# A change to a kernel

A Trainium2 kernel in Tile for eight cores. Each change is traced through the code before it is run; then its result is given, and at the end why.

## The inputs

From the reference program:

~~~python
D_MODEL = 1024
BATCH = 1
SEQ = 512
DEPTH = 1
RET_HEADS = 8
RET_DK = 64
RET_DV = 128
DN_HEADS = 8
DN_DK = 128
DN_DV = 128
CHUNK = 128
SHORT_CONV = 4
FFN_CONV = 3
D_FF = 2816
ROPE_BASE = 10000.0
EPS = 1e-6
GN_EPS = 1e-5
RET_QK = RET_HEADS * RET_DK
RET_V = RET_HEADS * RET_DV
DN_QK = DN_HEADS * DN_DK
DN_V = DN_HEADS * DN_DV
SPLITS = (RET_QK, RET_QK, RET_V, RET_V, DN_QK, DN_QK, DN_V, DN_V, DN_HEADS, DN_HEADS, D_MODEL, D_MODEL)
D_IN = sum(SPLITS)
DN_CONV_CH = 2 * DN_QK + DN_V
kernel_name = "retention_gated_deltanet_convffn_hybrid"
_drawn_inputs = setup_float32
def setup_float32(seed: int = 0) -> dict:
    key = jax.random.key(0)
    ks = jax.random.split(key, 20)
    f32 = jnp.float32
    nrm = lambda k, shape, s: jax.random.normal(k, shape, f32) * s
    dt = jnp.exp(jax.random.uniform(ks[6], (DEPTH, DN_HEADS), f32, np.log(1e-3), np.log(1e-1)))
    return {
        "x": jax.random.normal(ks[0], (BATCH, SEQ, D_MODEL), f32),
        "g_mix": 1.0 + nrm(ks[1], (DEPTH, D_MODEL), 0.05),
        "w_in": nrm(ks[2], (DEPTH, D_MODEL, D_IN), D_MODEL ** -0.5),
        "ret_norm_g": 1.0 + nrm(ks[3], (DEPTH, RET_V), 0.05),
        "dn_conv_w": nrm(ks[4], (DEPTH, SHORT_CONV, DN_CONV_CH), SHORT_CONV ** -0.5),
        "dn_a_log": jnp.log(jax.random.uniform(ks[5], (DEPTH, DN_HEADS), f32, 1.0, 16.0)),
        "dn_dt_bias": dt + jnp.log(-jnp.expm1(-dt)),
        "dn_norm_g": 1.0 + nrm(ks[7], (DEPTH, DN_DV), 0.05),
        "w_ret_br": nrm(ks[8], (DEPTH, RET_V, D_MODEL), RET_V ** -0.5),
        "w_dn_br": nrm(ks[9], (DEPTH, DN_V, D_MODEL), DN_V ** -0.5),
        "w_o": nrm(ks[10], (DEPTH, D_MODEL, D_MODEL), D_MODEL ** -0.5),
        "g_ffn": 1.0 + nrm(ks[11], (DEPTH, D_MODEL), 0.05),
        "w_up": nrm(ks[12], (DEPTH, D_MODEL, 2 * D_FF), D_MODEL ** -0.5),
        "ffn_conv_w": nrm(ks[13], (DEPTH, FFN_CONV, 2 * D_FF), FFN_CONV ** -0.5),
        "ffn_conv_b": nrm(ks[14], (DEPTH, 2 * D_FF), 0.01),
        "w_down": nrm(ks[15], (DEPTH, D_FF, D_MODEL), D_FF ** -0.5),
        "g_final": 1.0 + nrm(ks[16], (D_MODEL,), 0.05),
    }
def setup_float32(seed=0):
    import zlib
    import numpy as np
    out = dict(_drawn_inputs(seed))
    spreads = {}
    factors = {'ret_norm_g': 3.634, 'dn_norm_g': 3.374, 'ffn_conv_b': 8.0}
    for name, (base, spread) in spreads.items():
        noise = np.random.default_rng([zlib.crc32(name.encode()), seed]).standard_normal(out[name].shape)
        drawn = base * np.exp(spread * noise) if base else spread * noise
        out[name] = __import__('jax').numpy.asarray(drawn.astype(out[name].dtype))
    for name, factor in factors.items():
        out[name] = (out[name] * factor).astype(out[name].dtype)
    return out
def setup_inputs():
    return {k: jnp.asarray(v).astype(jnp.bfloat16) for k, v in setup_float32(0).items()}
~~~

## The kernel

This version passes the check below. Parts that the changes do not touch are left out, as marked.

~~~python
import numpy as np
import ml_dtypes
import concourse.bass as bass
from concourse import mybir
BF = mybir.dt.bfloat16
F32 = mybir.dt.float32
ACTF = mybir.ActivationFunctionType
ALU = mybir.AluOpType
NPB = ml_dtypes.bfloat16
T = 512
D = 1024
C = 128
NCH = 4
EPS = 1e-6
GN_EPS = 1e-5
FF = 2816
FFC = FF // 8
FTILES = [(0, 128), (128, 128), (256, 96)]
GROUPS = [list(range(8))]
def input_shard_spec():
    return {"w_down": (None, ("core_a", "core_b", "hbm"), None)}
def _consts():
    i = np.arange(128)
    ident = np.eye(128)
# ... lines 25 to 35 left out
    def blk(s):
        return i // s
# ... lines 38 to 60 left out
        tabs.append(np.concatenate([c2, s2, dm, zeta, cd], axis=1))
    return np.stack(tabs).reshape(8 * 128, -1).astype(np.float32)
HT_W = 512 * 2 + 128 + 2
def kernel(tc, ins, outs):
    nc = tc.nc
    V, S, P, PE, SY = nc.vector, nc.scalar, nc.gpsimd, nc.tensor, nc.sync
# ... lines 67 to 73 left out
    with tc.sbuf_pool(name="sb", bufs=1) as sb, tc.psum_pool(name="ps", bufs=5) as psp, tc.psum_pool(name="psf", bufs=3) as psf, tc.manual_schedule(engines={mybir.EngineType.PE, mybir.EngineType.Activation}):
        def ps(name, shape=(128, 512), dt=F32):
            return psp.tile(list(shape), dt, name=name, tag="ps")
        def pf_(name, shape=(128, 512), dt=F32):
            return psf.tile(list(shape), dt, name=name, tag="psf")
        def t_(name, shape, dt=BF, tag=None):
            return sb.tile(list(shape), dt, name=name, tag=tag or name)
        xs = t_("xs", [128, 4, D])
        wt = {}
# ... lines 83 to 95 left out
        w_o = t_("w_o", [128, 8, D])
        w_up = t_("w_up", [128, 8, 2 * FFC])
        w_dw = t_("w_dw", [128, 3, D])
        def win(off, width):
            return w_in[:, bass.ds(pid * width + off, width)].rearrange("(k p) c -> p k c", p=128)
        xr = x.rearrange("(t p) d -> p t d", p=128)
        S.preload_act_table_set("natural_log_exp_and_others")
        S.dma_start(out=rowG[:], in_=ins["g_mix"][0].rearrange("(k p) -> k p", p=128))
        S.dma_start(out=cb[:, 0:256], in_=cb_d[:, 0:256])
        for t in range(4):
            SY.dma_start(out=xs[:, t, :], in_=xr[:, t, :])
        P.dma_start(out=rowC[:], in_=ins["dn_conv_w"][0].rearrange("k (j h c) -> k j h c", j=3, h=8)[:, :, bass.ds(pid_g, 1), :])
        P.dma_start(out=sc2[:, 0:1], in_=ins["dn_a_log"][0:1, bass.ds(pid_g, 1)].broadcast_to([128, 1]))
        P.dma_start(out=sc2[:, 1:2], in_=ins["dn_dt_bias"][0:1, bass.ds(pid_g, 1)].broadcast_to([128, 1]))
# ... lines 110 to 115 left out
        P.dma_start(out=rowB[0:1, :], in_=ins["ret_norm_g"][0:1, bass.ds(pid_g * 128, 128)])
        P.dma_start(out=rowB[1:2, :], in_=ins["dn_norm_g"][0:1, :])
        P.dma_start(out=rowB[2:10, :], in_=ins["g_ffn"][0].rearrange("(k p) -> k p", p=128))
        P.dma_start(out=rowB[10:18, :], in_=ins["g_final"].rearrange("(k p) -> k p", p=128))
# ... lines 120 to 131 left out
        for hf in range(2):
# ... lines 133 to 139 left out
        ident, onesb, tri, tri_after, mUi, mUs, mLs, mBD, mO0, mO1, mO2, _s0, _s1 = (cb[:, 128 * n:128 * n + 128] for n in range(13))
# ... lines 141 to 143 left out
        for e in (EPS, EPS * 128.0, GN_EPS):
            epst[e] = t_(f"eps{len(epst)}", [128, 1], F32)
            V.memset(epst[e][:], e)
        def rsq(dst, src, tmp, scale, eps):
            S.activation(tmp, src, ACTF.Ln, scale=scale, bias=epst[eps][0:tmp.shape[0]])
            S.activation(dst, tmp, ACTF.Exp, scale=-0.5)
        def load_lnexp():
            S.preload_act_table_set("natural_log_exp_and_others")
        def load_silu():
            S.preload_act_table_set("silu_and_others")
        def b4(m):
            return m.unsqueeze(1).broadcast_to([128, 4, 128])
        def c4(tl):
            return tl.rearrange("p (c i) -> p c i", c=4)
# ... lines 158 to 162 left out
        r_d = t_("r_d", [128, 8, 64])
        def a2a(cc, dst, src, k):
            inc = cc.remote_dma_broadcast_einops(dst, src, remote_sem=cc.sems[k], rearrange="R p S f -> S p R f")
            cc.wait_inc(cc.sems[k], inc, acquire=[dst])
        with tc.collective(replica_groups=GROUPS, shared_outs=[r_g[0][:], r_g[1][:], r_r[:], r_d[:]], sems=4) as cc:
            uT = t_("uT", [128, 8, T])
            xn = t_("xn", [128, 4, D])
            ss = [t_(f"ss{t}", [128, 1], F32) for t in range(4)]
            rs = [t_(f"rs{t}", [128, 1], F32) for t in range(4)]
            parG = t_("parG", [128, 8], F32)
            parC = t_("parC", [128, 12], F32)
            wz = t_("wz", [128, T])
            V.memset(wz[:], 0.0)
            def warm(n):
                p = pf_("warm")
                for _ in range(n):
                    PE.matmul(p[:], wz[:, 0:128], wz[:], start=True, stop=True)
            warm(12)
            def sumsq(t):
                jk = sb.tile([128, D], BF, name="jk", tag=f"jk{t % 2}")
                if t % 2 == 0:
                    S.activation(jk[:], xs[:, t, :], ACTF.Square, accum_out=ss[t][:])
                else:
                    V.scalar_tensor_tensor(jk[:], xs[:, t, :], 1.0, xs[:, t, :], ALU.mult, ALU.mult, accum_out=ss[t][:])
            def xnorm(t):
                rsq(rs[t][:], ss[t][:], rs[t][:], 1.0 / D, EPS)
                V.tensor_scalar(xn[:, t, :], xs[:, t, :], rs[t][:], None, ALU.mult)
            sumsq(0)
            xnorm(0)
            sumsq(1)
            sumsq(2)
            xnorm(1)
            xnorm(2)
            sumsq(3)
            xnorm(3)
            pp = pf_("pp", [128, 8], BF)
            PE.transpose(pp[:], rowG[:], ident[0:8, 0:8])
            V.tensor_copy(parG[:], pp[:])
            for h in range(2):
                for k4 in range(2):
                    pt = ps("pt", [128, 4, 256], BF)
                    for tt in range(2):
                        for kk in range(4):
                            k = 4 * k4 + kk
                            PE.transpose(pt[:, kk, tt * 128:(tt + 1) * 128], xn[:, 2 * h + tt, k * 128:(k + 1) * 128], ident)
                    for kk in range(4):
                        k = 4 * k4 + kk
                        dst = uT[:, k, h * 256:(h + 1) * 256]
                        if k4 == 1:
                            S.activation(dst, pt[:, kk, :], ACTF.Copy, scale=parG[:, k:k + 1])
                        else:
                            V.tensor_scalar(dst, pt[:, kk, :], parG[:, k:k + 1], None, ALU.mult)
            def projT(w, name, pool=ps):
                p = pool(name)
                for k in range(8):
                    PE.matmul(p[:], w(k), uT[:, k, :], start=(k == 0), stop=(k == 7))
                return p
            pzz = pf_("pzz", [128, 2, 4])
            for c in range(4):
                for k in range(8):
                    PE.matmul(pzz[:, :, c], uT[:, k, c * 128:(c + 1) * 128], wba[:, k, :], start=(k == 0), stop=(k == 7))
            p_dk = projT(lambda k: wt["dk"][:, k, :], "pj")
            ppc = pf_("ppc", [128, 12], BF)
            PE.transpose(ppc[:], rowC[:], ident[0:12, 0:12])
            p_dq = projT(lambda k: wt["dq"][:, k, :], "pj")
            nea = t_("nea", [128, 1], F32)
            S.activation(nea[:], sc2[:, 0:1], ACTF.Exp)
            zc = t_("zc", [128, 2, 4], F32)
            dtb = t_("dtb", [128, 1], F32)
            V.tensor_copy(dtb[:], sc2[:, 1:2])
            V.tensor_scalar(zc[:, 0, :], pzz[:, 0, :], dtb[:], None, ALU.add)
            V.tensor_copy(zc[:, 1, :], pzz[:, 1, :])
            za = t_("zabs", [128, 2, 4], F32)
            S.activation(za[:], zc[:], ACTF.Abs)
            S.activation(za[:], za[:], ACTF.Exp, scale=-1.0)
            S.activation(za[:], za[:], ACTF.Ln, bias=1.0)
            gl = t_("gl", [128, 2, 4], F32)
            V.scalar_tensor_tensor(gl[:, 0, :], zc[:, 0, :], 0.0, za[:, 0, :], ALU.max, ALU.add)
            V.tensor_scalar(gl[:, 0, :], gl[:, 0, :], nea[:], -1.0, ALU.mult, ALU.mult)
            V.scalar_tensor_tensor(gl[:, 1, :], zc[:, 1, :], 0.0, za[:, 1, :], ALU.min, ALU.subtract)
            hl = t_("hl", [128, 2, 2, 4])
            nhl = t_("nhl", [128, 2, 2, 4])
            V.tensor_copy(hl[:, 0], gl[:])
            V.tensor_tensor(hl[:, 1], gl[:], hl[:, 0], ALU.subtract)
            V.tensor_scalar(nhl[:], hl[:], -1.0, None, ALU.mult)
            V.tensor_copy(parC[:], ppc[:])
            xp = {}
            y = {}
            def cs(c):
                return slice(c * 128, (c + 1) * 128)
            def conv_in(n, p, copy):
                xp[n] = t_("xp_" + n, [128, 3 + T])
                P.memset(xp[n][:, 0:3], 0.0)
                copy(xp[n][:, 3:], p[:])
            dgs = {}
            for j, n in ((1, "dk"), (0, "dq"), (2, "dv")):
                for k in range(4):
                    dgs[n, k] = t_(f"dg_{n}{k}", [128, 128])
                    P.tensor_scalar(dgs[n, k][:], ident, parC[:, 3 * k + j:3 * k + j + 1], None, ALU.mult)
            def g_conv(n, pool=ps):
                pcv = pool("pcv")
                for k in range(4):
                    PE.matmul(pcv[:], dgs[n, k][:], xp[n][:, k:k + T], start=(k == 0), stop=(k == 3))
                    yield .263
                y[n] = t_("y_" + n, [128, T])
                S.activation(y[n][:], pcv[:], ACTF.Silu)
            def run(g):
                for _ in g:
                    pass
            conv_in("dk", p_dk, S.copy)
            conv_in("dq", p_dq, V.tensor_copy)
            load_silu()
            run(g_conv("dk"))
            run(g_conv("dq"))
            load_lnexp()
            def rowc(p, s, w, c, rhs, **kw):
                PE.matmul(p[:, cs(c)], hl[:, s, w, c:c + 1].broadcast_to([128, 128]), rhs, **kw)
            pc = pf_("pc", [128, 5, 4])
            for s in range(2):
                PE.matmul(pc[:, 4, :], tri, nhl[:, s, 0, :], start=(s == 0), stop=(s == 1))
            for s in range(2):
                PE.matmul(pc[:, 0, :], tri_after, hl[:, s, 0, :], start=(s == 0), stop=(s == 1))
            for s in range(2):
                PE.matmul(pc[:, 1, :], tri, hl[:, s, 0, :], start=(s == 0), stop=False)
                PE.matmul(pc[:, 1, :], ident, hl[:, s, 1, :], start=False, stop=(s == 1))
            for s in range(2):
                PE.matmul(pc[:, 2, :], ident, hl[:, s, 1, :], start=(s == 0), stop=(s == 1))
            for s in range(2):
                PE.matmul(pc[:, 3, :], onesb, hl[:, s, 0, :], start=(s == 0), stop=(s == 1))
            pcs = t_("pcs", [128, 5, 4], F32)
            V.tensor_copy(pcs[:], pc[:])
            def decay(p, dst, mask):
                for c in range(4):
                    V.scalar_tensor_tensor(dst[:, cs(c)], p[:, cs(c)], pcs[:, 4, c:c + 1], mask, ALU.add, ALU.add)
                S.activation(dst[:], dst[:], ACTF.Exp)
            pGb = pf_("pGb")
# ... lines 299 to 304 left out
            def l2_sum(n, ones):
                sq = t_("sq_" + n, [128, T], tag="sq" + n)
                V.tensor_tensor(sq[:], y[n][:], y[n][:], ALU.mult)
                p = ps("pl2")
                PE.matmul(p[:], ones, sq[:], start=True, stop=True)
                return p
            def l2_fin(n, p, eps):
                e = t_("e_" + n, [128, T], F32, tag={"dk": "jk1", "dq": "jk0"}[n])
                r = t_("r_" + n, [128, T])
                rsq(r[:], p[:], e[:], 1.0, eps)
                V.tensor_tensor(y[n][:], y[n][:], r[:], ALU.mult)
                return y[n]
# ... lines 317 to 325 left out
            conv_in("dv", p_dv, S.copy)
            def tp4(src, pool=ps):
                p = pool("ptp", [128, 4, 128], BF)
                for c in range(4):
                    PE.transpose(p[:, c, :], src[:, c * 128:(c + 1) * 128], ident)
                return p
            def bc(col):
                return col.unsqueeze(2).broadcast_to([128, 4, 128])
            R = {}
            parB = t_("parB", [128, 18], F32)
            def g_mm(p, w):
                for k in range(8):
                    PE.matmul(p[:], wt[w][:, k, :], uT[:, k, :], start=(k == 0), stop=(k == 7))
                    yield .263
            def f_par():
                pp = pf_("ppB", [128, 18], BF)
                PE.transpose(pp[:], rowB[:], ident[0:18, 0:18])
                V.tensor_copy(parB[:], pp[:])
                yield .1
            def f_rqk():
                p = pf_("prq")
                yield from g_mm(p, "rqk")
                R["tc"] = t_("tc", [128, T])
                R["ts"] = t_("ts", [128, T])
                V.tensor_tensor(R["tc"][:], p[:], ht[:, 0:512], ALU.mult)
                V.tensor_tensor(R["ts"][:], p[:], ht[:, 512:1024], ALU.mult)
            def f_rot(n, h, eng):
                p = pf_("prot", [64, T])
                PE.matmul(p[:], sel[:, 2 * h, :], R["tc"][:], start=True, stop=False)
                yield .263
                PE.matmul(p[:], sel[:, 2 * h + 1, :], R["ts"][:], start=False, stop=True)
                yield .263
                R[n] = t_(n, [64, T])
                eng(R[n][:], p[:])
            def f_decay():
                p = pf_("pG")
                for c in range(4):
                    for s in range(2):
                        rowc(p, s, 0, c, tri, start=(s == 0), stop=(s == 1))
                    yield .13
                R["eG"] = t_("eG", [128, T], F32)
                S.activation(R["eG"][:], p[:], ACTF.Exp)
                R["LT"] = t_("LT", [128, T], F32)
                decay(p, R["LT"], mUi)
            def f_rv():
                p = pf_("prv", [128, 4, 128])
                for t in range(4):
                    for k in range(8):
                        PE.matmul(p[:, t, :], uT[:, k, t * 128:(t + 1) * 128], wt["rv"][:, k, :], start=(k == 0), stop=(k == 7))
                        yield .066
                mu = t_("mu", [128, 4], F32)
                V.reduce_sum(mu[:], p[:], axis=mybir.AxisListType.X)
                V.tensor_scalar(mu[:], mu[:], 1.0 / 128, None, ALU.mult)
                R["rv"] = t_("rv", [128, 4, 128])
                V.tensor_tensor(R["rv"][:], p[:], bc(mu[:]), ALU.subtract)
            def f_kz():
                p = pf_("pkz", [128, 4, 64], BF)
                for c in range(4):
                    PE.transpose(p[:, c, :], R["rk"][:, cs(c)], ident[0:64, 0:64])
                    yield .06
                R["kz"] = t_("kz", [128, 4, 64])
                S.activation(R["kz"][:], p[:], ACTF.Copy, scale=ht[:, 1152:1153])
            def f_sc():
                p = pf_("psc")
                for c in range(4):
                    PE.matmul(p[:, cs(c)], R["rk"][:, cs(c)], R["rq"][:, cs(c)], start=True, stop=True)
                    yield .066
                R["sc"] = t_("sc", [128, T])
                V.tensor_tensor(c4(R["sc"][:]), c4(p[:]), b4(ht[:, 1024:1152]), ALU.mult)
            def f_st():
                p = pf_("pSr", [64, 3, 128])
                Sr = [None]
                for c in range(3):
                    PE.matmul(p[:, c, :], R["kz"][:, c, :], R["rv"][:, c, :], start=True, stop=True)
                    yield .066
                for c in range(3):
                    s = t_(f"Sr{c}", [64, 128])
                    if c == 0:
                        V.tensor_copy(s[:], p[:, 0, :])
                    else:
                        V.scalar_tensor_tensor(s[:], Sr[c][:], ht[0:64, 1153:1154], p[:, c, :], ALU.mult, ALU.add)
                    Sr.append(s)
                R["Sr"] = Sr
            def f_pr():
                p = pf_("pr")
                for c in range(4):
                    PE.matmul(p[:, cs(c)], R["rv"][:, c, :], R["sc"][:, cs(c)], start=True, stop=(c == 0))
                    if c:
                        PE.matmul(p[:, cs(c)], R["Sr"][c][:], R["rq"][:, cs(c)], start=False, stop=True)
                    yield .13
                R["pr"] = p
            def f_gate(n, g):
                p = pf_("pz")
                yield from g_mm(p, n)
                R[n] = t_("zs_" + n, [128, T])
                S.activation(R[n][:], p[:], ACTF.Silu)
            def finish(p, zg, g, eps, dst, name, pool):
                sq = t_("fsq_" + name, [128, T], tag={"r": "sqdk", "d": "sqdq"}[name])
                S.activation(sq[:], p[:], ACTF.Square)
                pn = pool("pn")
                PE.matmul(pn[:], onesb, sq[:], start=True, stop=True)
                yield .263
                r = t_("fr_" + name, [128, T], F32, tag={"r": "w_dk", "d": "w_dq"}[name])
                m = t_("fm_" + name, [128, T])
                V.scalar_tensor_tensor(m[:], p[:], parB[:, g:g + 1], zg[:], ALU.mult, ALU.mult)
                rsq(r[:], pn[:], r[:], 1.0 / 128, eps)
                V.tensor_tensor(dst, m[:], r[:], ALU.mult)
            def f_ret():
                yield from finish(R["pr"], R["rg"], 0, GN_EPS, s_r[:].rearrange("p s i -> p (s i)"), "r", pf_)
                a2a(cc, r_r[:], s_r[:], 1)
            def f_gr():
                p = pf_("pgr")
                yield from g_mm(p, "gr")
                S.activation(s_g[0][:], p[:].rearrange("p (s i) -> p s i", s=8), ACTF.Tanh, scale=0.5)
                a2a(cc, r_g[0][:], s_g[0][:], 0)
            def f_gd():
                p = pf_("pgd")
                yield from g_mm(p, "gd")
                V.tensor_copy(s_g[1][:], p[:].rearrange("p (s i) -> p s i", s=8))
                a2a(cc, r_g[1][:], s_g[1][:], 3)
            def f_do(f):
                f()
                yield 0.0
            fills = [f_par(), f_rqk(), f_rot("rq", 0, S.copy), f_decay(), f_do(load_silu), g_conv("dv", pf_), f_gate("dz", 1), f_gate("rg", 0), f_gr(),
                     f_do(load_lnexp), f_rot("rk", 1, V.tensor_copy), f_rv(), f_kz(), f_sc(), f_st(), f_pr(), f_ret(), f_gd()]
            debt = [0.0]
            def F(budget):
                debt[0] += budget
                while fills and debt[0] > 0:
                    try:
                        debt[0] -= next(fills[0])
                    except StopIteration:
                        fills.pop(0)
            F(0.5)
            pg = ps("pg")
            for c in range(4):
                PE.matmul(pg[:, cs(c)], kT[:, cs(c)], kT[:, cs(c)], start=True, stop=True)
            AT = t_("AT", [128, T])
            Ad = t_("Ad", [128, T])
            AdT = t_("AdT", [128, T])
            V.tensor_tensor(AT[:], pg[:], LTb[:], ALU.mult)
            V.tensor_tensor(c4(AdT[:]), c4(AT[:]), b4(mBD), ALU.mult)
            F(1.0)
            pad = tp4(AdT)
            S.copy(c4(Ad[:]), pad[:])
            X1 = t_("X1", [128, T])
            V.tensor_tensor(c4(X1[:]), b4(ident), c4(AdT[:]), ALU.subtract)
            AO = []
            for l in range(3):
                a = t_(f"AO{l}", [128, T])
                P.tensor_tensor(c4(a[:]), c4(AT[:]), b4(mOff[l]), ALU.mult)
                AO.append(a)
            F(0.8)
            evn = [0]
            def ev(dst, p):
                evn[0] += 1
                if evn[0] % 2:
                    V.tensor_copy(dst, p)
                else:
                    S.copy(dst, p)
            def mm4(l, r):
                p = ps("ms")
                for c in range(4):
                    PE.matmul(p[:, cs(c)], l[:, cs(c)], r[:, cs(c)], start=True, stop=True)
                return p
            pairs = {}
            def out_tile(name):
                key = name[1:].rstrip("T") if name[0] != "A" else name.rstrip("T")
                tag = {"A2": "w_dk", "A4": "w_dq", "2": "w_dv", "4": "jk0", "8": "jk1"}.get(key)
                if tag:
                    if key not in pairs:
                        pairs[key] = t_("pair" + key, [128, 2, T], tag=tag)
                    return pairs[key][:, int(name[0] == "X" or name[-1] == "T"), :]
                return t_(name, [128, T])[:]
            def mmc(name, l, r, add=None, eng=None):
                p = mm4(l, r)
                o = out_tile(name)
                if add is None:
                    (eng or S.copy)(o, p[:])
                else:
                    V.tensor_tensor(o, p[:], add, ALU.add)
                return o
            T1 = t_("T1", [128, T])
            V.tensor_tensor(c4(T1[:]), b4(ident), c4(Ad[:]), ALU.subtract)
            X1, T1 = X1[:], T1[:]
            A2 = mmc("A2", AdT, Ad)
            A2T = mmc("A2T", Ad, AdT, eng=V.tensor_copy)
            F(1.1)
            A4 = mmc("A4", A2T, A2)
            X2 = mmc("X2", A2, X1, X1)
            A4T = mmc("A4T", A2, A2T)
            T2 = mmc("T2", X1, A2, T1)
            F(1.1)
            kn = tp4(kT)
            vk = t_("vk", [128, 4, 256])
            kdec = t_("kdec", [128, 4, 128])
            X4 = mmc("X4", A4, X2, X2)
            A8 = mmc("A8", A4T, A4)
            T4 = mmc("T4", X2, A4, T2)
            F(1.1)
            V.tensor_tensor(vk[:, :, 128:256], kn[:], bc(cols[:, 1, :]), ALU.mult)
            V.tensor_tensor(kdec[:], kn[:], bc(cols[:, 0, :]), ALU.mult)
            Tm = mmc("T8", X4, A8, T4)
            Xm = mmc("X8", A8, X4, X4)
            F(1.1)
            for l in range(3):
                p = mm4(AO[l], Tm)
                W = t_(f"W{l}", [128, T], tag=("xp_dk", "xp_dq", "W2")[l])
                V.tensor_tensor(c4(W[:]), b4(ident), c4(p[:]), ALU.subtract)
                F(1.1)
                if l < 2:
                    Tm2 = mmc(f"Tm{l}", Xm, W)
                    Xn = mmc(f"Xm{l}", W, Xm, eng=V.tensor_copy if l < 2 else None)
                    Tm = Tm2
                else:
                    Xn = mmc(f"Xm{l}", W, Xm, eng=V.tensor_copy if l < 2 else None)
                if l == 0:
                    vn = tp4(y["dv"])
                    V.tensor_tensor(vk[:, :, 0:128], vn[:], bc(cols[:, 2, :]), ALU.mult)
                if l == 1:
                    pa = ps("pa")
                    for c in range(4):
                        PE.matmul(pa[:, cs(c)], kT[:, cs(c)], qT[:, cs(c)], start=True, stop=True)
                    at = t_("at", [128, T])
                    V.tensor_tensor(at[:], pa[:], R["LT"][:], ALU.mult)
                    qd = t_("qd", [128, T])
                    V.tensor_tensor(qd[:], qT[:], R["eG"][:], ALU.mult)
                F(1.1)
                Xm = Xn
            uw = t_("uw", [128, 4, 256])
            for c2 in range(2):
                p = ps("puw", [128, 2, 256])
                for cc_ in range(2):
                    c = 2 * c2 + cc_
                    PE.matmul(p[:, cc_, :], Xm[:, cs(c)], vk[:, c, :], start=True, stop=True)
                (S.copy, V.tensor_copy)[c2](uw[:, 2 * c2:2 * c2 + 2, :], p[:])
            F(0.9)
            pM = ps("pM")
            pQ = ps("pQ")
            for c in range(1, 3):
                PE.matmul(pM[:, cs(c)], uw[:, c, 128:256], kdec[:, c, :], start=True, stop=True)
            for c in range(1, 4):
                PE.matmul(pQ[:, cs(c)], uw[:, c, 128:256], at[:, cs(c)], start=True, stop=True)
            QW = t_("QW", [128, T])
            MT = t_("MT", [128, 3, 128])
            for c in range(1, 3):
                V.scalar_tensor_tensor(MT[:, c, :], ident, cols[:, 3, c:c + 1], pM[:, cs(c)], ALU.mult, ALU.subtract)
            F(0.3)
            St = [None]
            for c in range(3):
                p = ps("pS", [128, 128])
                PE.matmul(p[:], kdec[:, c, :], uw[:, c, 0:128], start=True, stop=(c == 0))
                if c:
                    PE.matmul(p[:], MT[:, c, :], St[c][:], start=False, stop=True)
                s = t_(f"St{c}", [128, 128])
                S.copy(s[:], p[:])
                St.append(s)
                if c == 0:
                    V.tensor_tensor(QW[:, 128:], qd[:, 128:], pQ[:, 128:], ALU.subtract)
            po = ps("po")
            for c in range(4):
                PE.matmul(po[:, cs(c)], uw[:, c, 0:128], at[:, cs(c)], start=True, stop=(c == 0))
# ... lines 588 to 600 left out
        def tokmm(name, w, rhs):
            p = ps(name, [128, 8, 64])
            for d in range(8):
                for k in range(8):
                    PE.matmul(p[:, d, :], w[:, k, d * 128:(d + 1) * 128], rhs[:, k, :], start=(k == 0), stop=(k == 7))
            return p
# ... lines 607 to 609 left out
        yr = tokmm("yr", w_ret, r_r)
        V.scalar_tensor_tensor(m1[:], r_g[0][:], 1.0, yr[:], ALU.add, ALU.mult)
        load_silu()
        S.activation(thd[:], r_g[1][:], ACTF.Tanh, scale=0.5)
        load_lnexp()
        with tc.collective(replica_groups=GROUPS, shared_outs=[r_u[:], r_y[0][:], r_y[1][:], r_y[2][:], r_oa[:], r_ob[:]], sems=7) as cc:
            pf = pf_("pf", [128, 3, 8], BF)
            for i, (o, n) in enumerate(FTILES):
                PE.transpose(pf[0:n, i, :], frows[:, o:o + n], ident[0:8, 0:8])
            fpar = t_("fpar", [128, 3, 8], F32)
            V.tensor_copy(fpar[:, 0:2, :], pf[:, 0:2, :])
            V.tensor_copy(fpar[0:96, 2, :], pf[0:96, 2, :])
            dgf = []
            for hf in range(2):
                for k in range(3):
                    dg = t_(f"dgf{hf}{k}", [96, 96], tag=f"dg_{('dk', 'dq')[hf]}{k}")
                    P.tensor_scalar(dg[:], ident[0:96, 0:96], fpar[0:96, 2, 3 * hf + k:3 * hf + k + 1], None, ALU.mult)
                    dgf.append(dg)
            pxo = pf_("pxo", [128, 8, 64], BF)
            for k in range(8):
                PE.transpose(pxo[:, k, :], xo[:, k * 128:(k + 1) * 128], ident[0:64, 0:64])
            xoT = t_("xoT", [128, 8, 64], F32, tag="eG")
            S.copy(xoT[:], pxo[:])
            ph = pf_("ph", [128, 8, 64])
            def wo(src, k0, first, last):
                for d in range(8):
                    for k in range(k0, k0 + 4):
                        PE.matmul(ph[:, d, :], w_o[:, k, d * 128:(d + 1) * 128], src[:, k, :], start=(first and d == 0 and k == k0), stop=(last and d == 7 and k == k0 + 3))
            wo(m1, 0, True, False)
            wo(m1, 4, False, False)
            yd = tokmm("yd", w_dn, r_d)
            for hf in range(2):
                sl = slice(4 * hf, 4 * hf + 4)
                V.scalar_tensor_tensor(m2[:, sl], thd[:, sl], 1.0, yd[:, sl], ALU.add, ALU.mult)
                wo(m2, 4 * hf, False, hf == 1)
            hT = t_("hT", [128, 8, 64], F32, tag="tmpA")
            V.scalar_tensor_tensor(hT[:], ph[:], 0.5, xoT[:], ALU.mult, ALU.add)
            def rstd64(src, name, parts):
                sq = t_("q_" + name, [128, 8, 64], tag="sqdq")
                pn = ps("pn64", [128, 64])
                for d0, d1 in parts:
                    S.activation(sq[:, d0:d1], src[:, d0:d1], ACTF.Square)
                    for k in range(d0, d1):
                        PE.matmul(pn[:], onesb, sq[:, k, :], start=(k == 0), stop=(k == 7))
                r = t_("rr_" + name, [128, 64], F32)
                rsq(r[:], pn[:], r[:], 1.0 / D, EPS)
                return r[:].unsqueeze(1).broadcast_to([128, 8, 64])
            r2 = rstd64(hT, "h", [(0, 4), (4, 8)])
            warm(9)
            hg = t_("hg", [128, 8, 64], F32, tag="tmpB")
            P.tensor_tensor(hg[:], hT[:], parB[:, 2:10].unsqueeze(2).broadcast_to([128, 8, 64]), ALU.mult)
            s_u = t_("s_u", [128, 8, 64], tag="rq")
            V.tensor_tensor(s_u[:], hg[:], r2, ALU.mult)
            for hf in range(2):
                dst = r_u[:, hf].rearrange("p r k i -> p r (k i)")
                inc = cc.remote_dma_broadcast_einops(dst, s_u[:, 4 * hf:4 * hf + 4].rearrange("p k i -> p (k i)"), remote_sem=cc.sems[hf], repeat="R p f -> S p R f")
                cc.wait_inc(cc.sems[hf], inc, acquire=[dst])
            load_silu()
            act = t_("act", [128, 3, T])
            ups = {}
            for i, (o, n) in enumerate(FTILES):
                for hf in range(2):
                    ups[i, hf] = (ps, pf_)[(2 * i + hf) % 2]("pup")
            def upmm(i, hf, k0, k1):
                o, n = FTILES[i]
                for k in range(k0, k1):
                    PE.matmul(ups[i, hf][0:n].rearrange("p (r i) -> p r i", r=8), w_up[:, k, hf * FFC + o:hf * FFC + o + n], r_u[:, k // 4, :, k % 4, :], start=(k == 0), stop=(k == 7))
            cva = {i: t_(f"a0_{i}", [128, 2, T], F32, tag=("tmpA2", "ht")[i]) for i in range(2)}
            def tap(i, hf):
                n = FTILES[i][1]
                a0, p = cva[i][:, hf, :], ups[i, hf]
                S.activation(a0[0:n], p[0:n], ACTF.Identity, scale=fpar[0:n, i, 3 * hf + 2:3 * hf + 3], bias=fpar[0:n, i, 6 + hf:7 + hf])
                V.scalar_tensor_tensor(a0[0:n, 1:], p[0:n, 0:T - 1], fpar[0:n, i, 3 * hf + 1:3 * hf + 2], a0[0:n, 1:], ALU.mult, ALU.add)
                V.scalar_tensor_tensor(a0[0:n, 2:], p[0:n, 0:T - 2], fpar[0:n, i, 3 * hf:3 * hf + 1], a0[0:n, 2:], ALU.mult, ALU.add)
            def glu(i):
                n = FTILES[i][1]
                sg = t_(f"sg{i}", [128, T], tag=("A", "AT")[i])
                S.activation(sg[0:n], cva[i][0:n, 0, :], ACTF.Silu)
                V.tensor_tensor(act[0:n, i, :], cva[i][0:n, 1, :], sg[0:n], ALU.mult)
            upp = [t_(f"upp{hf}", [96, 2 + T]) for hf in range(2)]
            for hf in range(2):
                P.memset(upp[hf][:, 0:2], 0.0)
            upmm(0, 0, 0, 4)
            upmm(0, 1, 0, 4)
            upmm(0, 0, 4, 8)
            tap(0, 0)
            upmm(0, 1, 4, 8)
            tap(0, 1)
            upmm(2, 0, 0, 8)
            S.copy(upp[0][:, 2:], ups[2, 0][0:96])
            upmm(2, 1, 0, 8)
            glu(0)
            S.copy(upp[1][:, 2:], ups[2, 1][0:96])
            upmm(1, 0, 0, 8)
            tap(1, 0)
            pcf = []
            for hf in range(2):
                pcf.append((ps, pf_)[hf]("pcf"))
                for k in range(3):
                    PE.matmul(pcf[hf][0:96], dgf[3 * hf + k][:], upp[hf][:, k:k + T], start=(k == 0), stop=(k == 2))
            upmm(1, 1, 0, 8)
            tap(1, 1)
            sg2 = t_("sg2", [128, T], tag="at")
            S.activation(sg2[0:96], pcf[0][0:96], ACTF.Silu, bias=fpar[0:96, 2, 6:7])
            V.scalar_tensor_tensor(act[0:96, 2, :], pcf[1][0:96], fpar[0:96, 2, 7:8], sg2[0:96], ALU.add, ALU.mult)
            glu(1)
            pds = {}
            def down(d, i, first, last):
                n = FTILES[i][1]
                if first:
                    pds[d] = (ps, pf_)[d % 2]("pdn")
                PE.matmul(pds[d][:], w_dw[0:n, i, d * 128:(d + 1) * 128], act[0:n, i, :], start=first, stop=last)
            EX = [(0, 4), (4, 6), (6, 8)]
            for d in range(4):
                down(d, 0, True, False)
                down(d, 2, False, False)
            for x_, (d0, d1) in enumerate(EX):
                for d in range(d0, d1):
                    if d >= 4:
                        down(d, 0, True, False)
                        down(d, 2, False, False)
                    down(d, 1, False, True)
                    (V.tensor_copy, S.copy)[d % 2](s_y[x_][:, :, d - d0, :], pds[d][:].rearrange("p (s i) -> p s i", s=8))
                a2a(cc, r_y[x_][:].rearrange("p r d i -> p r (d i)"), s_y[x_][:].rearrange("p r d i -> p r (d i)"), 2 + x_)
            load_lnexp()
            yo = t_("yo", [128, 8, 64], F32, tag="LT")
            for x_, (d0, d1) in enumerate(EX):
                p = ps("psum", [128, d1 - d0, 64])
                for r in range(8):
                    PE.matmul(p[:], ident, r_y[x_][:, r], start=(r == 0), stop=(r == 7))
                V.tensor_tensor(yo[:, d0:d1, :], p[:], hT[:, d0:d1, :], ALU.add)
            yg = t_("yg", [128, 8, 64], F32, tag="tmpC")
            P.tensor_tensor(yg[:], yo[:], parB[:, 10:18].unsqueeze(2).broadcast_to([128, 8, 64]), ALU.mult)
            r3 = rstd64(yo, "y", EX)
            ob = t_("ob", [128, 8, 64], tag="rk")
            V.tensor_tensor(ob[:], yg[:], r3, ALU.mult)
            for hf in range(2):
                pot = ps("pot", [64, 4, 128], BF)
                for k in range(4):
                    PE.transpose(pot[:, k, :], ob[:, 4 * hf + k, :], ident)
                (V.tensor_copy, S.copy)[hf](s_o[hf][:], pot[:].rearrange("p k c -> p (k c)"))
                r_o = (r_oa, r_ob)[hf]
                inc = cc.remote_dma_broadcast_einops(r_o[:], s_o[hf][:], remote_sem=cc.sems[5 + hf], repeat="R p f -> S p R f")
                cc.wait_inc(cc.sems[5 + hf], inc, acquire=[r_o[:]])
        for hf in range(2):
            SY.dma_start(out=out.rearrange("(r p) c -> p r c", p=64)[:, :, 512 * hf:512 * hf + 512], in_=(r_oa, r_ob)[hf][:])
~~~

## The check

Each version is built for the chip and then run in the instruction-level simulator with its race detector on. The run must end, and the outputs must be finite and agree with the reference within bounds. A version can fail by a data race, a semaphore race, a deadlock, NaN or inf, wrong values, a read of memory that it has not written, or a refusal by the build. The simulator fills memory that was never written with NaN and refuses most reads of bytes that still belong to an earlier tile. Tile gives a tile its slot at its first write; tiles of one tag take their slots in the order in which the code first writes them, while other ready work may be reordered; a deadlock over slots is found when the kernel is built.

## Change 1, to the kernel above

~~~diff
--- before.py
+++ after.py
@@ -177,7 +177,7 @@
                 p = pf_("warm")
                 for _ in range(n):
                     PE.matmul(p[:], wz[:, 0:128], wz[:], start=True, stop=True)
-            warm(12)
+            warm(9)
             def sumsq(t):
                 jk = sb.tile([128, D], BF, name="jk", tag=f"jk{t % 2}")
                 if t % 2 == 0:
@@ -199,32 +199,50 @@
             PE.transpose(pp[:], rowG[:], ident[0:8, 0:8])
             V.tensor_copy(parG[:], pp[:])
             for h in range(2):
-                for k4 in range(2):
-                    pt = ps("pt", [128, 4, 256], BF)
-                    for tt in range(2):
-                        for kk in range(4):
-                            k = 4 * k4 + kk
-                            PE.transpose(pt[:, kk, tt * 128:(tt + 1) * 128], xn[:, 2 * h + tt, k * 128:(k + 1) * 128], ident)
-                    for kk in range(4):
-                        k = 4 * k4 + kk
+                pts = []
+                for q, (k0, k1) in enumerate(((0, 3), (3, 6), (6, 8))):
+                    pts.append(((ps, ps, pf_)[q]("pt", [128, k1 - k0, 256], BF), k0, k1, q == 1))
+                for tt in range(2):
+                    for pt, k0, k1, _ in pts:
+                        for k in range(k0, k1):
+                            PE.transpose(pt[:, k - k0, tt * 128:(tt + 1) * 128], xn[:, 2 * h + tt, k * 128:(k + 1) * 128], ident)
+                for pt, k0, k1, act_ in pts:
+                    for k in range(k0, k1):
                         dst = uT[:, k, h * 256:(h + 1) * 256]
-                        if k4 == 1:
-                            S.activation(dst, pt[:, kk, :], ACTF.Copy, scale=parG[:, k:k + 1])
+                        if act_:
+                            S.activation(dst, pt[:, k - k0, :], ACTF.Copy, scale=parG[:, k:k + 1])
                         else:
-                            V.tensor_scalar(dst, pt[:, kk, :], parG[:, k:k + 1], None, ALU.mult)
+                            V.tensor_scalar(dst, pt[:, k - k0, :], parG[:, k:k + 1], None, ALU.mult)
             def projT(w, name, pool=ps):
                 p = pool(name)
                 for k in range(8):
                     PE.matmul(p[:], w(k), uT[:, k, :], start=(k == 0), stop=(k == 7))
                 return p
             pzz = pf_("pzz", [128, 2, 4])
-            for c in range(4):
+            def zz(c):
                 for k in range(8):
                     PE.matmul(pzz[:, :, c], uT[:, k, c * 128:(c + 1) * 128], wba[:, k, :], start=(k == 0), stop=(k == 7))
-            p_dk = projT(lambda k: wt["dk"][:, k, :], "pj")
             ppc = pf_("ppc", [128, 12], BF)
             PE.transpose(ppc[:], rowC[:], ident[0:12, 0:12])
+            V.tensor_copy(parC[:], ppc[:])
+            dgs = {}
+            for j, n in ((1, "dk"), (0, "dq"), (2, "dv")):
+                for k in range(4):
+                    dgs[n, k] = t_(f"dg_{n}{k}", [128, 128])
+                    (V if n == 'dk' else P).tensor_scalar(dgs[n, k][:], ident, parC[:, 3 * k + j:3 * k + j + 1], None, ALU.mult)
+            warm(3)
+            zz(0)
+            zz(1)
+            xp = {}
+            def conv_in(n, p, copy):
+                xp[n] = t_("xp_" + n, [128, 3 + T])
+                P.memset(xp[n][:, 0:3], 0.0)
+                copy(xp[n][:, 3:], p[:])
+            p_dk = projT(lambda k: wt["dk"][:, k, :], "pj")
+            zz(2)
+            zz(3)
             p_dq = projT(lambda k: wt["dq"][:, k, :], "pj")
+            conv_in("dk", p_dk, V.tensor_copy)
             nea = t_("nea", [128, 1], F32)
             S.activation(nea[:], sc2[:, 0:1], ACTF.Exp)
             zc = t_("zc", [128, 2, 4], F32)
@@ -245,31 +263,22 @@
             V.tensor_copy(hl[:, 0], gl[:])
             V.tensor_tensor(hl[:, 1], gl[:], hl[:, 0], ALU.subtract)
             V.tensor_scalar(nhl[:], hl[:], -1.0, None, ALU.mult)
-            V.tensor_copy(parC[:], ppc[:])
-            xp = {}
             y = {}
             def cs(c):
                 return slice(c * 128, (c + 1) * 128)
-            def conv_in(n, p, copy):
-                xp[n] = t_("xp_" + n, [128, 3 + T])
-                P.memset(xp[n][:, 0:3], 0.0)
-                copy(xp[n][:, 3:], p[:])
-            dgs = {}
-            for j, n in ((1, "dk"), (0, "dq"), (2, "dv")):
-                for k in range(4):
-                    dgs[n, k] = t_(f"dg_{n}{k}", [128, 128])
-                    P.tensor_scalar(dgs[n, k][:], ident, parC[:, 3 * k + j:3 * k + j + 1], None, ALU.mult)
             def g_conv(n, pool=ps):
                 pcv = pool("pcv")
                 for k in range(4):
                     PE.matmul(pcv[:], dgs[n, k][:], xp[n][:, k:k + T], start=(k == 0), stop=(k == 3))
                     yield .263
                 y[n] = t_("y_" + n, [128, T])
-                S.activation(y[n][:], pcv[:], ACTF.Silu)
+                if n != "dv":
+                    S.activation(y[n][:], pcv[:], ACTF.Silu)
+                else:
+                    xp["pcv"] = pcv
             def run(g):
                 for _ in g:
                     pass
-            conv_in("dk", p_dk, S.copy)
             conv_in("dq", p_dq, V.tensor_copy)
             load_silu()
             run(g_conv("dk"))
@@ -446,8 +455,11 @@
             def f_do(f):
                 f()
                 yield 0.0
-            fills = [f_par(), f_rqk(), f_rot("rq", 0, S.copy), f_decay(), f_do(load_silu), g_conv("dv", pf_), f_gate("dz", 1), f_gate("rg", 0), f_gr(),
-                     f_do(load_lnexp), f_rot("rk", 1, V.tensor_copy), f_rv(), f_kz(), f_sc(), f_st(), f_pr(), f_ret(), f_gd()]
+            def f_dvs():
+                S.activation(y["dv"][:], xp["pcv"][:], ACTF.Silu)
+                yield 0.0
+            fills = [f_par(), f_rqk(), f_rv(), f_rot("rq", 0, S.copy), f_rot("rk", 1, S.copy), f_decay(), f_kz(), g_conv("dv", pf_), f_sc(), f_do(load_silu), f_dvs(), f_st(), f_gate("dz", 1), f_gate("rg", 0), f_pr(), f_gr(),
+                     f_do(load_lnexp), f_ret(), f_gd()]
             debt = [0.0]
             def F(budget):
                 debt[0] += budget
@@ -456,7 +468,6 @@
                         debt[0] -= next(fills[0])
                     except StopIteration:
                         fills.pop(0)
-            F(0.5)
             pg = ps("pg")
             for c in range(4):
                 PE.matmul(pg[:, cs(c)], kT[:, cs(c)], kT[:, cs(c)], start=True, stop=True)
@@ -559,7 +570,7 @@
                     c = 2 * c2 + cc_
                     PE.matmul(p[:, cc_, :], Xm[:, cs(c)], vk[:, c, :], start=True, stop=True)
                 (S.copy, V.tensor_copy)[c2](uw[:, 2 * c2:2 * c2 + 2, :], p[:])
-            F(0.9)
+            F(0.5)
             pM = ps("pM")
             pQ = ps("pQ")
             for c in range(1, 3):
@@ -630,11 +641,11 @@
                 PE.transpose(pxo[:, k, :], xo[:, k * 128:(k + 1) * 128], ident[0:64, 0:64])
             xoT = t_("xoT", [128, 8, 64], F32, tag="eG")
             S.copy(xoT[:], pxo[:])
-            ph = pf_("ph", [128, 8, 64])
+            ph = [(ps, pf_)[h]("ph", [128, 4, 64]) for h in range(2)]
             def wo(src, k0, first, last):
                 for d in range(8):
                     for k in range(k0, k0 + 4):
-                        PE.matmul(ph[:, d, :], w_o[:, k, d * 128:(d + 1) * 128], src[:, k, :], start=(first and d == 0 and k == k0), stop=(last and d == 7 and k == k0 + 3))
+                        PE.matmul(ph[d // 4][:, d % 4, :], w_o[:, k, d * 128:(d + 1) * 128], src[:, k, :], start=(first and d % 4 == 0 and k == k0), stop=(last and d % 4 == 3 and k == k0 + 3))
             wo(m1, 0, True, False)
             wo(m1, 4, False, False)
             yd = tokmm("yd", w_dn, r_d)
@@ -643,7 +654,8 @@
                 V.scalar_tensor_tensor(m2[:, sl], thd[:, sl], 1.0, yd[:, sl], ALU.add, ALU.mult)
                 wo(m2, 4 * hf, False, hf == 1)
             hT = t_("hT", [128, 8, 64], F32, tag="tmpA")
-            V.scalar_tensor_tensor(hT[:], ph[:], 0.5, xoT[:], ALU.mult, ALU.add)
+            for h in range(2):
+                V.scalar_tensor_tensor(hT[:, 4 * h:4 * h + 4], ph[h][:], 0.5, xoT[:, 4 * h:4 * h + 4], ALU.mult, ALU.add)
             def rstd64(src, name, parts):
                 sq = t_("q_" + name, [128, 8, 64], tag="sqdq")
                 pn = ps("pn64", [128, 64])
@@ -695,24 +707,21 @@
             tap(0, 0)
             upmm(0, 1, 4, 8)
             tap(0, 1)
+            upmm(1, 0, 0, 8)
+            tap(1, 0)
+            upmm(1, 1, 0, 8)
+            glu(0)
+            tap(1, 1)
             upmm(2, 0, 0, 8)
             S.copy(upp[0][:, 2:], ups[2, 0][0:96])
+            glu(1)
             upmm(2, 1, 0, 8)
-            glu(0)
             S.copy(upp[1][:, 2:], ups[2, 1][0:96])
-            upmm(1, 0, 0, 8)
-            tap(1, 0)
             pcf = []
-            for hf in range(2):
+            def cmm(hf):
                 pcf.append((ps, pf_)[hf]("pcf"))
                 for k in range(3):
                     PE.matmul(pcf[hf][0:96], dgf[3 * hf + k][:], upp[hf][:, k:k + T], start=(k == 0), stop=(k == 2))
-            upmm(1, 1, 0, 8)
-            tap(1, 1)
-            sg2 = t_("sg2", [128, T], tag="at")
-            S.activation(sg2[0:96], pcf[0][0:96], ACTF.Silu, bias=fpar[0:96, 2, 6:7])
-            V.scalar_tensor_tensor(act[0:96, 2, :], pcf[1][0:96], fpar[0:96, 2, 7:8], sg2[0:96], ALU.add, ALU.mult)
-            glu(1)
             pds = {}
             def down(d, i, first, last):
                 n = FTILES[i][1]
@@ -720,15 +729,23 @@
                     pds[d] = (ps, pf_)[d % 2]("pdn")
                 PE.matmul(pds[d][:], w_dw[0:n, i, d * 128:(d + 1) * 128], act[0:n, i, :], start=first, stop=last)
             EX = [(0, 4), (4, 6), (6, 8)]
-            for d in range(4):
+            cmm(0)
+            for d in range(3):
                 down(d, 0, True, False)
-                down(d, 2, False, False)
+            cmm(1)
+            sg2 = t_("sg2", [128, T], tag="at")
+            S.activation(sg2[0:96], pcf[0][0:96], ACTF.Silu, bias=fpar[0:96, 2, 6:7])
+            V.scalar_tensor_tensor(act[0:96, 2, :], pcf[1][0:96], fpar[0:96, 2, 7:8], sg2[0:96], ALU.add, ALU.mult)
+            for d in range(3):
+                down(d, 1, False, False)
+            down(3, 0, True, False)
+            down(3, 1, False, False)
             for x_, (d0, d1) in enumerate(EX):
                 for d in range(d0, d1):
                     if d >= 4:
                         down(d, 0, True, False)
-                        down(d, 2, False, False)
-                    down(d, 1, False, True)
+                        down(d, 1, False, False)
+                    down(d, 2, False, True)
                     (V.tensor_copy, S.copy)[d % 2](s_y[x_][:, :, d - d0, :], pds[d][:].rearrange("p (s i) -> p s i", s=8))
                 a2a(cc, r_y[x_][:].rearrange("p r d i -> p r (d i)"), s_y[x_][:].rearrange("p r d i -> p r (d i)"), 2 + x_)
             load_lnexp()
~~~

### Trace

1. The hunks in order.
   - `warm(12)` becomes `warm(9)`.
   - The transposes into `uT` use three `pt` tiles per half (k 0-3, 3-6, 6-8), on tags `ps`, `ps`, `psf`.
   - The `pzz` matmuls become `zz` calls, two before and two after `p_dk`; `dgs`, `conv_in` and `parC` move earlier, `warm(3)` is added, and the `dk` diagonals go to Vector.
   - `g_conv("dv")` no longer runs Silu; it leaves its PSUM tile in `xp["pcv"]`.
   - `f_dvs` does that Silu, and `fills` is reordered.
   - `F(0.5)` is removed, and `F(0.9)` becomes `F(0.5)`.
   - `ph` splits into two tiles.
   - The FFN tiles run 0, 1, 2, with the conv matmuls and `down` reordered to 0, 1, 2.

2. The `pt` split. Tile 0 is [128, 3, 256] in bf16, which is 1536 bytes per partition; the third is 1024 bytes. Both fit a 2 KiB bank. For k=5, `k - k0` is 2, inside the shape; for k=7 it is 1. Each `uT[:, k, half]` is written once: k 0-2 and 6-7 on Vector, 3-5 on ScalarE. Two halves take four `ps` tiles out of five slots and two `psf` tiles out of three. Every k from 0 to 7 is covered.

3. The early `parC`. Does `V.tensor_copy(parC[:], ppc[:])` find its writers? `PE.transpose(ppc[:], rowC[:], ...)` stands directly above it, and `parC` is created beside `parG`. `dgs` then reads `parC` and `ident`. The index 3*3+2 = 11 is the last of 12 columns. Both SBUF operands start at partition 0, so the quadrants agree. This closes on the writer being the line above.

4. `pzz` across other groups. `zz(0)` and `zz(1)` run before `p_dk`, `zz(2)` and `zz(3)` after it. Each column group starts and stops within one call, and all four write one bank. Does a later `start` harm a finished column? The Trainium skill's PSUM page says `first_mm` clears bits, not data, and no earlier column accumulates again. `zc` reads `pzz` after `zz(3)`. First writes on `psf` are `ppc`, `warm`, `pzz`: three slots, with `ppc` released by the `parC` copy.

5. `conv_in("dk", p_dk, V.tensor_copy)` now stands after `p_dq`. It writes `xp_dk[:, 3:]` from a complete `p_dk`, and the memset fills columns 0 to 2. `g_conv("dk")` reads it later. The names `xp` and `dgs` are defined before use.

6. The fill order and `y["dv"]`. The reader is `vn = tp4(y["dv"])`, in the loop at `l == 0`, after that trip's first `F(1.1)`. The writer is now `S.activation(y["dv"][:], xp["pcv"][:], ACTF.Silu)` in `f_dvs`. Does `F` reach `f_dvs` in time?
   The budgets granted by then, with `F(0.5)` gone, are 1.0, 0.8, four times 1.1 (after `A2T`, after `T2`, after `T4`, after `Xm`), and 1.1 after `W0`. The sum is 1.0 + 0.8 + 4.4 + 1.1 = 7.3. `debt` carries over, so the generators stop at the first yield whose cumulative cost reaches 7.3.

7. Cumulative costs in the new order:
   - `f_par` 0.1
   - `f_rqk` 8 × .263 = 2.104, total 2.204
   - `f_rv` 32 × .066 = 2.112, total 4.316
   - `f_rot("rq")` .526, total 4.842
   - `f_rot("rk")` .526, total 5.368
   - `f_decay` 4 × .13 = .52, total 5.888
   - `f_kz` 4 × .06 = .24, total 6.128
   - `g_conv("dv")` 4 × .263 = 1.052, total 7.180
   
   At 7.180 the debt is still 0.12, so `g_conv` is resumed. It creates `y["dv"]`, stores `xp["pcv"]` and ends. `f_sc` starts: its first yield gives 7.246 and its second 7.312, which is past 7.3, so `F` returns. Two yields of `f_sc`, `f_do(load_silu)` and `f_dvs` remain in the list.

8. Between that `F` and `vn`, the code only issues the `mmc` calls for `Tm0` and `Xm0`, neither of which calls `F`. So `tp4(y["dv"])` is issued with `y["dv"]` a tile object that nothing has written. The dictionary key exists, so Python does not stop. The transposes read `src[:, c*128:(c+1)*128]` for c from 0 to 3, all 512 columns.
   The Silu enters the program only at the next `F(1.1)`, at the end of trip `l == 0`, when the total granted is 8.4. Could scheduling put the Silu first? A dependency of the read on a write traced later does not arise, since a read traced first makes the later write wait for it. PE and Activation are also under `tc.manual_schedule`.

9. Cross-check with the old order: granted by `vn` was 7.8 with `F(0.5)`. The needed total was 0.1 + 2.104 + .526 + .52 + 1.052 = 4.302, and the Silu sat inside `g_conv`. The old order had margin; the new one misses by the rest of `f_sc`. The printed `F` is defined after `fills`, and no omitted line lies between its definition and `vn`, so the sum is complete.

10. Other consumers of fills. `R["LT"]` and `R["eG"]` at `l == 1` need a total past 5.888 and resumption, which 7.3 already gives. `pcv` held over `f_sc` uses two of three `psf` slots.

11. The tail. `ph[h]` is [128, 4, 64], with `first` at d % 4 == 0 once per tile; the two tiles sit in separate banks, so one tile's `start` does not clear the other's. `down` starts with tile 0 and stops with tile 2, after `act[0:96, 2]` is written. `pcf[0]` exists after `cmm(0)` and `pcf[1]` after `cmm(1)`, before their readers. For `d` = 0 to 3, tiles 0 and 1 are accumulated before the stop. `glu(1)` precedes every `down(d, 1)`.

12. Weighing. The only fault found is certain: it follows from the order in which the Python traces, on every schedule. The tile `y_dv` has its own tag, so no earlier data stands there, and its slot would come only at a first write that is traced later. The read is expected to be caught as a read of memory never written. A build refusal over a tile without a slot is a lesser possibility, as are NaN reaching an output or a wait cycle.

Verdict before the run: it reads memory that it has not written, or goes out of bounds (chance of passing: 3 in 100).

### Result

The version produced NaN or inf.

~~~text
concourse.bass_interp.WorkerFailure: Worker process crashed during simulation: 1 (exit code 1), 2 (exit code 1), 3 (exit code 1), 4 (exit code 1), 5 (exit code 1), 6 (exit code 1), 7 (exit code 1), 8 (exit code 1)
Worker 1 raised bass_rust.NonfiniteError: ptp_713 has 65536 nan elements, 100%
(The other workers' errors are in this exception's `raised`, and on stderr.)
~~~

## Trying a fix

Steps 6 to 8 found this fault: ptp_713 is the PSUM tile of tp4(y["dv"]), and its 65536 nan elements are all 128 × 512 transposed values, read unwritten. f_dvs must be traced within the granted 7.3, so its zero-cost entries belong directly after g_conv, at 7.180.

~~~diff
--- before.py
+++ after.py
@@ -459,5 +459,5 @@
                 S.activation(y["dv"][:], xp["pcv"][:], ACTF.Silu)
                 yield 0.0
-            fills = [f_par(), f_rqk(), f_rv(), f_rot("rq", 0, S.copy), f_rot("rk", 1, S.copy), f_decay(), f_kz(), g_conv("dv", pf_), f_sc(), f_do(load_silu), f_dvs(), f_st(), f_gate("dz", 1), f_gate("rg", 0), f_pr(), f_gr(),
+            fills = [f_par(), f_rqk(), f_rv(), f_rot("rq", 0, S.copy), f_rot("rk", 1, S.copy), f_decay(), f_kz(), g_conv("dv", pf_), f_do(load_silu), f_dvs(), f_sc(), f_st(), f_gate("dz", 1), f_gate("rg", 0), f_pr(), f_gr(),
                      f_do(load_lnexp), f_ret(), f_gd()]
             debt = [0.0]
~~~

At 7.180 a debt of 0.12 remains. It resumes g_conv, passes both zero-cost entries and reaches f_sc, so the Silu is traced before vn. f_sc still precedes f_st and f_pr, and pcv leaves its psf slot sooner. The remaining risk is the tail: load_lnexp now falls beyond the 13.6 granted by printed calls, likely in the left-out drain, beside the other finish. Chance of passing: 85 in 100.

The patched version passed the check.

The run confirms that tracing the Silu before `vn` ends the NaN; the patched version was not run on a chip. The fault is cured, not hidden. Given up is `f_sc` between the conv matmuls and their Silu. "must be traced within the granted 7.3" holds only while the grants and the place of `vn` stay as they are: a larger grant before `vn`, or a later `vn`, could also put the Silu first. The `load_lnexp` risk came with the change, not the patch, and "likely in the left-out drain" guesses at left-out lines.

## Why change 1 failed

Tile orders a read and a write of one tile by the order in which they are traced, so a read traced before the tile's only write does not wait for it. `F` sets that order here: a generator's instructions are traced only once the granted budget reaches them. Before the change 4.302 was needed against 7.8 granted, with the Silu inside `g_conv`.

On a chip the transposes would read whatever bytes lay there instead of the Silu's result, so the V half of `vk` would be wrong: the printed order shows real harm, not only a checker's objection.

The trace in hindsight. The verdict was right that the version fails and why; the expected report was not. Steps 6 to 8 decided it, and their sums hold on a recount. Step 12 is false in "The read is expected to be caught as a read of memory never written": the read was executed, and `NonfiniteError` reported its NaN. The result settles that step's open doubts: the build gave a program, and no wait cycle came first. Step 12's remark on when the slot is given is not tested by the message. Step 9's 7.8 and 4.302 hold. The trace named no second fault, and the patched version, which moves only `f_sc`, showed none.

To carry over. When a budgeted list of generators is reordered, or a write is moved from one generator to a later one, sum the costs up to that write and compare them with the budget granted before its first reader.
